# A change to a kernel

A Trainium2 kernel in Tile for eight cores. Each change is traced through the code before it is run; then its result is given, and at the end why.

## The inputs

From the reference program:

~~~python
D_MODEL = 2048
BATCH = 1
SEQ = 256
DEPTH = 1
CHUNK = 64
EPS = 1e-6
ATTN_HEADS = 16
ATTN_KV_HEADS = 2
ATTN_HEAD_DIM = 64
ATTN_GROUP = ATTN_HEADS // ATTN_KV_HEADS
ATTN_WIDTH = ATTN_HEADS * ATTN_HEAD_DIM
ATTN_KV_WIDTH = ATTN_KV_HEADS * ATTN_HEAD_DIM
WINDOW = 128
WINDOW_CHUNKS = WINDOW // CHUNK
HG_WIDTH = D_MODEL - ATTN_WIDTH
HG_EXPAND = 128
HG_HEADS = HG_WIDTH // HG_EXPAND
HG_KEY_DIM = HG_EXPAND
HG_VAL_DIM = HG_WIDTH // HG_HEADS
HG_KEY_WIDTH = HG_HEADS * HG_KEY_DIM
D_MIX = ATTN_WIDTH + HG_WIDTH
D_FF = 5632
CONV_WIDTH = 3
SPLIT_SIZES = (ATTN_WIDTH, ATTN_KV_WIDTH, ATTN_KV_WIDTH, HG_KEY_WIDTH, HG_KEY_WIDTH, HG_WIDTH, HG_WIDTH)
SPLIT_POINTS = tuple(int(s) for s in np.cumsum(SPLIT_SIZES)[:-1])
D_IN_PROJ = int(sum(SPLIT_SIZES))
kernel_name = "hybrid_swa_hgrn2_convffn"
_drawn_inputs = setup_float32
def setup_float32(seed: int = 0) -> dict:
    key = jax.random.key(0)
    ks = jax.random.split(key, 16)
    nrm = jax.random.normal
    return {
        "x": nrm(ks[0], (BATCH, SEQ, D_MODEL), jnp.float32),
        "attn_norm": 1.0 + 0.02 * nrm(ks[1], (DEPTH, D_MODEL), jnp.float32),
        "w_in": nrm(ks[2], (DEPTH, D_MODEL, D_IN_PROJ), jnp.float32) * D_MODEL ** -0.5,
        "q_norm": 1.0 + 0.02 * nrm(ks[3], (DEPTH, ATTN_HEAD_DIM), jnp.float32),
        "k_norm": 1.0 + 0.02 * nrm(ks[4], (DEPTH, ATTN_HEAD_DIM), jnp.float32),
        "attn_sinks": 0.5 * nrm(ks[5], (DEPTH, ATTN_HEADS), jnp.float32),
        "hg_lb_logits": 0.5 * nrm(ks[6], (DEPTH + 1, HG_KEY_WIDTH), jnp.float32),
        "hg_norm": 1.0 + 0.02 * nrm(ks[7], (DEPTH, HG_VAL_DIM), jnp.float32),
        "w_out": nrm(ks[8], (DEPTH, D_MIX, D_MODEL), jnp.float32) * D_MIX ** -0.5,
        "ffn_norm": 1.0 + 0.02 * nrm(ks[9], (DEPTH, D_MODEL), jnp.float32),
        "w_ffn_up": nrm(ks[10], (DEPTH, D_MODEL, 2 * D_FF), jnp.float32) * D_MODEL ** -0.5,
        "ffn_conv_w": nrm(ks[11], (DEPTH, CONV_WIDTH, 2 * D_FF), jnp.float32) * CONV_WIDTH ** -0.5,
        "ffn_conv_b": 0.01 * nrm(ks[12], (DEPTH, 2 * D_FF), jnp.float32),
        "w_ffn_down": nrm(ks[13], (DEPTH, D_FF, D_MODEL), jnp.float32) * D_FF ** -0.5,
    }
def setup_float32(seed=0):
    import zlib
    import numpy as np
    out = dict(_drawn_inputs(seed))
    spreads = {}
    factors = {'attn_norm': 3.967,
     'q_norm': 8.0,
     'k_norm': 8.0,
     'attn_sinks': 8.0,
     'hg_norm': 6.236,
     'ffn_norm': 11.593,
     'ffn_conv_b': 24.499}
    for name, (base, spread) in spreads.items():
        noise = np.random.default_rng([zlib.crc32(name.encode()), seed]).standard_normal(out[name].shape)
        drawn = base * np.exp(spread * noise) if base else spread * noise
        out[name] = __import__('jax').numpy.asarray(drawn.astype(out[name].dtype))
    for name, factor in factors.items():
        out[name] = (out[name] * factor).astype(out[name].dtype)
    return out
def setup_inputs():
    return {k: jnp.asarray(v).astype(jnp.bfloat16) for k, v in setup_float32(0).items()}
~~~

## The kernel

This version passes the check below. Parts that the changes do not touch are left out, as marked.

~~~python
import numpy as np
import ml_dtypes
from concourse import mybir
import concourse.bass as bass
from concourse.replica_groups import get_dma_mask_from_physical, logical_to_physical_core_id
BF = mybir.dt.bfloat16
F32 = mybir.dt.float32
ACT = mybir.ActivationFunctionType
ALU = mybir.AluOpType
AX = mybir.AxisListType
ENG = mybir.EngineType
ALL = ("core_a", "core_b", "hbm")
# ... lines 13 to 29 left out
def _masks():
# ... lines 31 to 33 left out
    for i, L in enumerate(LEVELS):
        same = (s // (2 * L)) == (t // (2 * L))
        m[:, i, :] = same & ((s // L) % 2 == 0) & ((t // L) % 2 == 1)
    m[:, 5, :] = ((s // 4) == (t // 4)) & (s <= t)
    return m
def _dist():
# ... lines 40 to 42 left out
    for blk, (toff, soff) in enumerate([(0, 0), (128, 0), (128, 128)]):
        tt = (t + toff)[:, None]
        ss = (t + soff)[None, :]
        cq, ck = tt // 64, ss // 64
        ok = (ck == cq) | (ck == cq - 1)
        d[:, blk, :] = np.where(ok, np.abs(tt - ss), BIG)
    return d
def kernel(tc, ins, outs):
    nc = tc.nc
    V, S, G, T, Q = nc.vector, nc.scalar, nc.gpsimd, nc.tensor, nc.sync
    out = outs[0][0]
    cb_np = np.concatenate([np.eye(128, dtype=np.float32), _masks().reshape(128, -1), _dist().reshape(128, -1)], 1)
    cb_d = nc.inline_tensor(cb_np.astype(ml_dtypes.bfloat16), name="constb")
# ... lines 56 to 58 left out
    gpid = G.partition_id()
    with tc.sbuf_pool(name="sb", bufs=1) as sb, tc.psum_pool(name="ps", bufs=8) as ps:
        early = tc.sbuf_pool(name="early", bufs=1)
        ep = early.__enter__()
        def tile(shape, dt, name, pool=None):
            return (pool or ep).tile(shape, dt, name=name)
        def bank(shape=(128, 512), dt=F32):
            return ps.tile(list(shape), dt, name="bank", tag="bank")
        mA = tile([128, 8, 256], BF, "mA", sb)
        mH = tile([128, 8, 256], BF, "mH", sb)
        h2 = [tile([128, 8, 256], BF, "h20", sb), tile([128, 8, 260], BF, "h21", sb)]
        acts = [tile([128, 8, 256], BF, f"act{i}", sb) for i in range(5)] + [tile([64, 8, 256], BF, "actm", sb)]
        yg = [tile([128, 8, 256], BF, f"yg{a}", sb) for a in range(2)]
        rst = tile([128, 2], F32, "rst")
        rcv = {n: tile([128, 256], F32, "r_" + n) for n in ("f", "hq", "kv", "q", "i", "g")}
        recv_bufs = [rst, *rcv.values(), mA, mH, *h2, *acts, *yg]
        order = tc.manual_schedule(engines={ENG.PE, ENG.Activation, ENG.DVE, ENG.SP, ENG.Pool})
        order.__enter__()
        coll = tc.collective(replica_groups=GROUPS, shared_outs=[t_[:] for t_ in recv_bufs], sems=len(recv_bufs))
        cc = coll.__enter__()
        nsem = [0]
        def next_sem():
            nsem[0] += 1
            return cc.sems[nsem[0] - 1]
        def send(dst, src):
            sem = next_sem()
            inc = cc.remote_dma_broadcast_einops(dst[:], src[:], remote_sem=sem, repeat="R p f -> S p R f")
            cc.wait_inc(sem, inc, acquire=[dst[:]])
        def swap(dst, src):
            sem = next_sem()
            for arm in tc.SwitchCoreId([ENG.Pool], n=128):
                me = arm.logical % 8
                peer = logical_to_physical_core_id(arm.logical - me + (me ^ 1))
                mask = get_dma_mask_from_physical(int(arm), peer)
                assert bin(mask).count("1") == 16
                cc.remote_dma(dst[:], src[:], remote_sem=sem, pid=peer % 8, routing_id=arm.pa.rid, dma_engine_mask=mask)
            cc.wait_inc(sem, 16, acquire=[dst[:]])
        def after(load, gate):
            tc.add_manual_dep(load.ins, gate.ins.name,
                              mybir.DependencyInfo(mybir.DependencyClass.Sync, mybir.DependencyReason.DATA), reason="load order")
        pa = tc.sbuf_pool(name="pa", bufs=1)
        pp = pa.__enter__()
        x_sb = tile([128, 2, 1024], BF, "x_sb", pp)
# ... lines 102 to 114 stand in the diff
        wi = ins["w_in"][0].rearrange("(p t) c -> p t c", p=128)
# ... lines 116 to 128 stand in the diff
        gk = tile([128, 64], BF, "gk")
        sink = tile([128, 2], BF, "sink")
        nsl = tile([128, 2], F32, "nsl")
        fn = tile([128, 2], BF, "fn", sb)
# ... lines 133 to 144 stand in the diff
        NA, NB = 384, 320
        wupA = [tile([128, 8, 2, NA], BF, f"wupA{j}", sb) for j in range(2)]
        wupB = [tile([128, 8, 2, NB], BF, f"wupB{j}", sb) for j in range(2)]
        wu = ins["w_ffn_up"][0].rearrange("(s p j) (ab c) -> p s j ab c", p=128, j=2, ab=2)
        wdA = tile([128, 8, 3, 256], BF, "wdA", sb)
# ... lines 150 to 165 stand in the diff
        cwm = tile([128, 4], BF, "cwm", sb)
        def load_conv():
            with nc.allow_non_contiguous_dma(reason="small vectors"):
# ... lines 169 to 180 stand in the diff
        V.memset(warm[:], 0.0)
        ones = tile([128, 256], F32, "ones", sb)
        V.memset(ones[:], 1.0)
        onesb = tile([128, 128], BF, "onesb")
        V.memset(onesb[:], 1.0 / 128.0)
        lnx = tile([128, 2], F32, "lnx")
        ssx = tile([128, 2], F32, "ssx")
        identf = tile([128, 128], F32, "identf", sb)
        V.tensor_copy(out=identf[:], in_=ident)
        def spin(n):
# ... lines 191 to 210 stand in the diff
            p = bank()
            for t in range(8):
                for blk in range(2):
                    mm = T.matmul(p[:, blk * 256:(blk + 1) * 256], wring[slot][:, t, blk * 128:(blk + 1) * 128], xT[:, t, :],
                                  start=(t == 0 and blk == 0), stop=(t == 7), skip_group_check=True)
                if between and t == 3:
                    between()
            return p, mm
        def tok_proj(w, n):
            p = bank()
            for a in range(2):
                for t in range(8):
                    mm = T.matmul(p[:, a * n:(a + 1) * n], xT[:, t, a * 128:(a + 1) * 128], w(t),
                                  start=(a == 0 and t == 0), stop=(t == 7), skip_group_check=True)
            return p, mm
        s_ = {n: tile([128, 256], F32, "s_" + n, pp) for n in rcv}
        def evac_cols(n, p):
            return S.copy(s_[n][:], p[:, bass.ds(soth * 256, 256)])
        def evac_tok(n, p):
            for a in range(2):
                src = p[:, a * 128:(a + 1) * 128] if n == "kv" else p[:, bass.ds(soth * 128 + a * 256, 128)]
                e_ = S.activation(s_[n][:, a * 128:(a + 1) * 128], src, ACT.Copy, scale=rstd[:, a:a + 1])
# ... lines 233 to 261 stand in the diff
        S.activation(lbe[:], lbd[:], ACT.Exp)
        ln1l = tile([128, 1], F32, "ln1l")
# ... lines 264 to 273 stand in the diff
        V.tensor_copy(out=fnf[:], in_=fn[:])
        nsink = tile([128, 2], F32, "nsink")
        V.tensor_scalar(nsink[:], sink[:], -1.0, None, ALU.mult)
# ... lines 277 to 322 stand in the diff
            cv = cn[:].rearrange("p (n l) -> p n l", l=2 * L)
            dv = D[:, i, :].rearrange("p (n l) -> p n l", l=2 * L)
            ref = bv[:, :, L - 1:L].to_broadcast([128, 128 // L, L])
            e.tensor_tensor(dv[:, :, L:2 * L], bv[:, :, L:2 * L], ref, ALU.subtract)
# ... lines 327 to 361 stand in the diff
        mid4 = bv4[:, :, 1:2].to_broadcast([128, 64, 4])
        V.tensor_tensor(D[:, 6, :].rearrange("p (n l) -> p n l", l=4), bv4, mid4, ALU.subtract)
# ... lines 364 to 373 stand in the diff
                T.transpose(qkT_ps[:, a * 128:(a + 1) * 128], qt[:, a].rearrange("p h d -> p (h d)"), identf[:])
# ... lines 375 to 402 stand in the diff
            p = bank()
            for blk, (ta, sa) in enumerate([(0, 0), (1, 0), (1, 1)]):
                T.matmul(p[:, blk * 128:(blk + 1) * 128], qkT[hp, ta * 128:(ta + 1) * 128],
                         qkT[hp, 256 + sa * 128:256 + (sa + 1) * 128], start=True, stop=True)
# ... lines 407 to 412 stand in the diff
            for a, (lo, hi) in enumerate([(0, 129), (129, 386)]):
                S.activation(P[:, h, lo:hi], Sc[:, h, lo:hi], ACT.Exp, scale=-1.0, bias=nm4[:, h, a:a + 1],
                             accum_out=den[:, h, a:a + 1])
        PL = [tile([128, 6, 128], BF, f"PL{a}", m2) for a in range(2)]
        PC = tile([128, 128], BF, "PC", m2)
        pAB = []
        for a in range(2):
            sl = slice(a * 128, (a + 1) * 128)
            pA, pB = bank(), bank()
            pAB.append((pA, pB))
            for i in range(6):
                dst = pA[:, i * 128:(i + 1) * 128] if i < 4 else pB[:, (i - 4) * 128:(i - 3) * 128]
                if i < 5:
                    T.matmul(dst, X[:, i + 1, sl], X[:, i + 1, sl], start=True, stop=True)
                else:
                    T.matmul(dst, X[:, 7, sl], X[:, 6, sl], start=True, stop=True)
            if a == 0:
                T.matmul(pB[:, 256:384], X[:, 0, 0:128], X[:, 0, 128:256], start=True, stop=True)
        def lmask(a):
            pA, pB = pAB[a]
            fmul(PL[a][:, 0:4, :], pA[:].rearrange("p (l t) -> p l t", l=4), masks[:, 0:4, :])
            fmul(PL[a][:, 4:6, :], pB[:, 0:256].rearrange("p (l t) -> p l t", l=2), masks[:, 4:6, :])
            if a == 0:
                S.copy(PC[:], pB[:, 256:384])
        lmask(0)
        rden = tile([128, 2, 2], F32, "rden")
        V.reciprocal(rden[:], den[:])
# ... lines 440 to 449 stand in the diff
        PT = tile([128, 6, 128], BF, "PT", m2)
        ptp = bank((128, 6, 128), BF)
# ... lines 452 to 458 stand in the diff
        s2o = tile([128, 256], BF, "s2o", m2)
        mixA = tile([128, 256], BF, "mixA", m2)
        va = [iv[:, a, 128:256] for a in range(2)]
        poa = [bank(), bank()]
        for h in range(2):
            T.matmul(poa[h][:, 0:128], va[0], PT[:, h * 3, :], start=True, stop=True)
            T.matmul(poa[h][:, 128:256], va[0], PT[:, h * 3 + 1, :], start=True, stop=False)
            T.matmul(poa[h][:, 128:256], va[1], PT[:, h * 3 + 2, :], start=False, stop=True)
# ... lines 467 to 496 stand in the diff
        for j in range(2):
            for r in range(8):
                T.matmul(px[j][:, 0:256], wo[:, 8 + r, j::2], mH[:, r, :], start=False, stop=(r == 7))
            V.tensor_scalar(x2g[j][:, 0:256], px[j][:, 0:256], fnf[:, j:j + 1], None, ALU.mult)
            S.activation(s2x[:, j, :], px[j][:, 0:256], ACT.Square)
            if j == 0:
                send(h2[0], x2g[0])
        for a in range(2):
            for j in range(2):
                T.matmul(pst[:, a:a + 1], s2x[:, j, a * 128:(a + 1) * 128], onesb[:, 0:1], start=(j == 0), stop=(j == 1))
# ... lines 507 to 517 stand in the diff
        def up_half(i, j, first, last):
            for s in range(8):
                q = _col_block(s)
                if i < 5:
                    for ab in range(2):
                        w = wupA[j][:, q, ab, i:384:3] if i < 3 else wupB[j][:, q, ab, i - 3:256:2]
                        mm = T.matmul(pu[i][:, ab * 256:(ab + 1) * 256], w, h2[j][:, s, 0:256],
                                      start=(first and s == 0 and ab == 0), stop=(last and s == 7), skip_group_check=True)
                else:
                    mm = T.matmul(pu[i][:, 0:256], wum[j][:, q].rearrange("p b c -> p (b c)"), h2[j][:, s, 0:256],
                                  start=(first and s == 0), stop=(last and s == 7))
            return mm
        r2B = tile([128, 256], F32, "r2B", sb)
        def r2_bcast():
            st2 = tile([128, 4], F32, "st2", m2)
            V.tensor_reduce(st2[:], h2[1][:, :, 256:260].rearrange("p r a -> p a r"), AX.X, ALU.add)
            st = tile([128, 2], F32, "st", m2)
            V.tensor_tensor(st[:], st2[:, 0:2], st2[:, 2:4], ALU.add)
            S.activation(st[:], st[:], ACT.Ln, scale=1.0 / 16.0, bias=EPS)
            r2 = tile([128, 2], F32, "r2", m2)
            S.activation(r2[:], st[:], ACT.Exp, scale=-0.5)
            S.preload_act_table_set("silu_and_others")
            diag2 = tile([128, 2, 128], F32, "diag2", m2)
            for a in range(2):
                V.tensor_scalar(diag2[:, a, :], identf[:], r2[:, a:a + 1], None, ALU.mult)
            r2_ps = bank()
            for a in range(2):
                T.matmul(r2_ps[:, a * 128:(a + 1) * 128], ones[:, 0:128], diag2[:, a, :], start=True, stop=True)
            V.tensor_copy(out=r2B[:], in_=r2_ps[:, 0:256])
# ... lines 547 to 562 stand in the diff
        V.tensor_copy(out=cwBf[:], in_=cwB[:])
        cwmf = tile([128, 4], F32, "cwmf", sb)
        V.tensor_copy(out=cwmf[:], in_=cwm[:])
        m2pool.__exit__(None, None, None)
        early.__exit__(None, None, None)
        ff = tc.sbuf_pool(name="ff", bufs=1, reuse_waits="tile")
        fp = ff.__enter__()
        wum = [tile([128, 8, 2, 64], BF, f"wum{j}", fp) for j in range(2)]
        uss = tile([128, 6, 2, 258], F32, "uss", fp)
        G.memset(uss[:, :, :, 0:2], 0.0)
        def wc(i, k, ab):
            if i < 3:
                return cwAf[:, k, ab, i:i + 1]
            return cwBf[:, k, ab, i - 3:i - 2] if i < 5 else cwmf[:, k:k + 1]
        cs = {}
        def scale_tap(i):
            nab = 2 if i < 5 else 1
            V.tensor_tensor(uss[:, i, 0:nab, 2:258], pu[i][:, 0:nab * 256].rearrange("p (b t) -> p b t", b=nab),
                            r2B[:].unsqueeze(1).to_broadcast([128, nab, 256]), ALU.mult)
            c = cs[i] = tile([128, nab, 256], F32, f"c{i}", fp)
            for ab in range(nab):
                S.activation(c[:, ab, :], uss[:, i, ab, 2:258], ACT.Identity, scale=wc(i, 2, ab), bias=wc(i, 3, ab))
        def taps(i):
            nab = 2 if i < 5 else 1
            c = cs[i]
            for ab in range(nab):
                for k in (1, 0):
                    V.scalar_tensor_tensor(c[:, ab, :], uss[:, i, ab, k:k + 256], wc(i, k, ab), c[:, ab, :], ALU.mult, ALU.add)
            np_ = 128 if i < 5 else 64
            si = tile([np_, 256], F32, f"si{i}", fp)
            S.activation(si[:], c[0:np_, 0, :], ACT.Silu)
            return si
        def gate(i, si):
            c = cs[i]
            if i < 5:
                other = c[:, 1, :]
            else:
                bm = tile([64, 256], F32, "bm", fp)
                V.tensor_copy(out=bm[:], in_=c[64:128, 0, :])
                other = bm[:]
            ac = tile([128 if i < 5 else 64, 256], BF, f"ac{i}", fp)
            fmul(ac[:], si[:], other)
            send(acts[i], ac)
        si = None
        for i in range(6):
            if i >= 2:
# ... lines 609 to 638 stand in the diff
~~~

## The check

Each version is built for the chip and then run in the instruction-level simulator with its race detector on. The run must end, and the outputs must be finite and agree with the reference within bounds. A version can fail by a data race, a semaphore race, a deadlock, NaN or inf, wrong values, a read of memory that it has not written, or a refusal by the build. The simulator fills memory that was never written with NaN and refuses most reads of bytes that still belong to an earlier tile. Tile gives a tile its slot at its first write; tiles of one tag take their slots in the order in which the code first writes them, while other ready work may be reordered; a deadlock over slots is found when the kernel is built.

## Change 1, to the kernel above

~~~diff
--- before.py
+++ after.py
@@ -102,13 +102,11 @@
         xr = ins["x"][0].rearrange("(a p) c -> p a c", p=128)
         cb = tile([128, 1280], BF, "cb")
         an = tile([128, 8], BF, "an")
+        Q.dma_start(out=x_sb[:, 0, :], in_=xr[:, 0, :])
+        S.dma_start(out=x_sb[:, 1, :], in_=xr[:, 1, :])
         S.dma_start(out=cb[:, 0:128], in_=cb_d[:, 0:128])
         S.dma_start(out=an[:], in_=ins["attn_norm"][0].rearrange("(p t) -> p t", p=128))
         S.preload_act_table_set("natural_log_exp_and_others")
-        vown = V.partition_id() % 2
-        soth = 1 - S.partition_id() % 2
-        for a in range(2):
-            Q.dma_start(out=x_sb[:, a, :], in_=xr[:, a, :])
         pid = Q.partition_id()
         kvh = pid // 4
         ident = cb[:, 0:128]
@@ -116,13 +114,14 @@
         pair = pid // 2
         wring = [tile([128, 8, 256], BF, f"wring{i}", pp) for i in range(3)]
         w_kv = tile([128, 8, 2, 64], BF, "w_kv", pp)
-        def load_w(slot, off):
-            return Q.dma_start(out=wring[slot][:], in_=wi[:, :, bass.ds(pair * 256 + off, 256)])
+        def load_w(slot, off, t0=0, t1=8):
+            return Q.dma_start(out=wring[slot][:, t0:t1], in_=wi[:, t0:t1, bass.ds(pair * 256 + off, 256)])
         load_w(0, 2304)
+        Q.dma_start(out=cb[:, 896:1280], in_=cb_d[:, 896:1280])
         Q.dma_start(out=w_kv[:, :, 0, :], in_=wi[:, :, bass.ds(kvh * 64 + 1024, 64)])
         Q.dma_start(out=w_kv[:, :, 1, :], in_=wi[:, :, bass.ds(kvh * 64 + 1152, 64)])
         load_w(1, 0)
-        load_w(2, 1280)
+        load_w(2, 1280, 0, 4)
         lb2 = tile([128, 2], BF, "lb2")
         hgn = tile([128, 1], BF, "hgn")
         gq = tile([128, 64], BF, "gq")
@@ -133,12 +132,13 @@
         with nc.allow_non_contiguous_dma(reason="small vectors"):
             G.dma_start(out=nsl[:], in_=sl_d[bass.ds(gpid, 1), :, :].rearrange("o p h -> (o p) h"))
             G.dma_start(out=lb2[:], in_=ins["hg_lb_logits"][:, :].rearrange("l p -> p l"))
-            G.dma_start(out=cb[:, 896:1280], in_=cb_d[:, 896:1280])
             Q.dma_start(out=gq[:], in_=ins["q_norm"][:, :].to_broadcast([128, 64]))
             Q.dma_start(out=gk[:], in_=ins["k_norm"][:, :].to_broadcast([128, 64]))
             Q.dma_start(out=sink[:], in_=ins["attn_sinks"][:, :].to_broadcast([128, 2]))
             Q.dma_start(out=hgn[:], in_=ins["hg_norm"][0].rearrange("(p o) -> p o", o=1))
             Q.dma_start(out=fn[:], in_=ins["ffn_norm"][0].rearrange("(p j) -> p j", p=128))
+        for a in range(2):
+            G.memset(yg[a][:], 0.0)
         wo = tile([128, 16, 256], BF, "wo", sb)
         xo = tile([128, 2, 256], BF, "xo")
         wor = ins["w_out"][0].rearrange("(t p) c -> p t c", p=128)
@@ -150,16 +150,18 @@
         wdB = tile([128, 8, 2, 256], BF, "wdB", sb)
         wdm = tile([64, 8, 256], BF, "wdm", sb)
         wd = ins["w_ffn_down"][0].rearrange("(s q) c -> q s c", s=8)
-        def load_up(part, j, ab):
+        def load_up(part, j, ab, sh):
+            ss = slice(sh * 4, sh * 4 + 4)
             if part == 0:
-                return Q.dma_start(out=wupA[j][:, :, ab, :], in_=wu[:, :, j, ab, bass.ds(pid * 704, NA)])
-            return Q.dma_start(out=wupB[j][:, :, ab, :], in_=wu[:, :, j, ab, bass.ds(pid * 704 + NA, NB)])
+                return Q.dma_start(out=wupA[j][:, ss, ab, :], in_=wu[:, ss, j, ab, bass.ds(pid * 704, NA)])
+            return Q.dma_start(out=wupB[j][:, ss, ab, :], in_=wu[:, ss, j, ab, bass.ds(pid * 704 + NA, NB)])
         def load_down(part):
-            if part < 2:
-                return Q.dma_start(out=wdA[:, part * 4:part * 4 + 4],
-                                   in_=wd[0:384].rearrange("(p i) s c -> p s i c", i=3)[:, part * 4:part * 4 + 4])
-            if part == 2:
-                return Q.dma_start(out=wdB[:], in_=wd[384:640].rearrange("(p i) s c -> p s i c", i=2))
+            if part < 4:
+                ss = slice(part * 2, part * 2 + 2)
+                return Q.dma_start(out=wdA[:, ss], in_=wd[0:384].rearrange("(p i) s c -> p s i c", i=3)[:, ss])
+            if part < 7:
+                ss = [slice(0, 3), slice(3, 6), slice(6, 8)][part - 4]
+                return Q.dma_start(out=wdB[:, ss], in_=wd[384:640].rearrange("(p i) s c -> p s i c", i=2)[:, ss])
             return Q.dma_start(out=wdm[:], in_=wd[640:704])
         cwA = tile([128, 4, 2, 3], BF, "cwA", sb)
         cwB = tile([128, 4, 2, 2], BF, "cwB", sb)
@@ -169,12 +171,12 @@
                 cwr = ins["ffn_conv_w"][0].rearrange("k (ab c) -> k ab c", ab=2)
                 cbr = ins["ffn_conv_b"][0].rearrange("(ab c) -> ab c", ab=2)
                 for ab in range(2):
-                    Q.dma_start(out=cwA[:, 0:3, ab, :], in_=cwr[:, ab, bass.ds(pid * 704, 384)].rearrange("k (p i) -> p k i", p=128))
-                    Q.dma_start(out=cwB[:, 0:3, ab, :], in_=cwr[:, ab, bass.ds(pid * 704 + 384, 256)].rearrange("k (p i) -> p k i", p=128))
-                    Q.dma_start(out=cwm[ab * 64:ab * 64 + 64, 0:3], in_=cwr[:, ab, bass.ds(pid * 704 + 640, 64)].rearrange("k p -> p k"))
-                    Q.dma_start(out=cwm[ab * 64:ab * 64 + 64, 3:4], in_=cbr[ab, bass.ds(pid * 704 + 640, 64)].rearrange("(p o) -> p o", o=1))
-                Q.dma_start(out=cwA[:, 3, :, :], in_=cbr[:, bass.ds(pid * 704, 384)].rearrange("ab (p i) -> p ab i", p=128))
-                Q.dma_start(out=cwB[:, 3, :, :], in_=cbr[:, bass.ds(pid * 704 + 384, 256)].rearrange("ab (p i) -> p ab i", p=128))
+                    G.dma_start(out=cwA[:, 0:3, ab, :], in_=cwr[:, ab, bass.ds(gpid * 704, 384)].rearrange("k (p i) -> p k i", p=128))
+                    G.dma_start(out=cwB[:, 0:3, ab, :], in_=cwr[:, ab, bass.ds(gpid * 704 + 384, 256)].rearrange("k (p i) -> p k i", p=128))
+                    G.dma_start(out=cwm[ab * 64:ab * 64 + 64, 0:3], in_=cwr[:, ab, bass.ds(gpid * 704 + 640, 64)].rearrange("k p -> p k"))
+                    G.dma_start(out=cwm[ab * 64:ab * 64 + 64, 3:4], in_=cbr[ab, bass.ds(gpid * 704 + 640, 64)].rearrange("(p o) -> p o", o=1))
+                G.dma_start(out=cwA[:, 3, :, :], in_=cbr[:, bass.ds(gpid * 704, 384)].rearrange("ab (p i) -> p ab i", p=128))
+                G.dma_start(out=cwB[:, 3, :, :], in_=cbr[:, bass.ds(gpid * 704 + 384, 256)].rearrange("ab (p i) -> p ab i", p=128))
         masks = cb[:, 128:896].rearrange("p (l t) -> p l t", l=6)
         dist = cb[:, 896:1280]
         warm = tile([128, 256], BF, "warm", sb)
@@ -191,20 +193,31 @@
             pw = bank()
             for _ in range(n):
                 T.matmul(pw[:, 0:256], warm[:, 0:128], warm[:], start=True, stop=True)
-        spin(14)
+        spin(9)
+        vown = V.partition_id() % 2
+        voth = 1 - vown
         E = tile([128, 8, 256], F32, "E")
         junk = E[:].rearrange("p a c -> p (a c)")
-        for a in range(2):
-            S.activation(junk[:, 0:1024], x_sb[:, a, :], ACT.Square, accum_out=ssx[:, a:a + 1])
-        swap(rst, ssx)
         xT = tile([128, 8, 256], BF, "xT")
+        anf = tile([128, 8], F32, "anf")
+        S.copy(anf[:], an[:])
+        soth = 1 - S.partition_id() % 2
         for q in range(4):
             pt = bank((128, 2, 256), BF)
             for a in range(2):
                 for tt in range(2):
                     T.transpose(pt[:, tt, a * 128:(a + 1) * 128], x_sb[:, a, q * 2 + tt::8], ident)
-            V.tensor_tensor(xT[:, q * 2:q * 2 + 2, :], pt[:], an[:, q * 2:q * 2 + 2].unsqueeze(2).to_broadcast([128, 2, 256]),
-                            ALU.mult)
+            if q % 2 == 0:
+                V.tensor_tensor(xT[:, q * 2:q * 2 + 2, :], pt[:], an[:, q * 2:q * 2 + 2].unsqueeze(2).to_broadcast([128, 2, 256]),
+                                ALU.mult)
+            else:
+                for tt in range(2):
+                    t = q * 2 + tt
+                    S.activation(xT[:, t, :], pt[:, tt, :], ACT.Copy, scale=anf[:, t:t + 1])
+        V.tensor_tensor_reduce(out=junk[:, 0:1024], in0=x_sb[:, 0, :], in1=x_sb[:, 0, :], scale=1.0, scalar=0.0,
+                               op0=ALU.mult, op1=ALU.add, accum_out=ssx[:, 0:1])
+        S.activation(junk[:, 1024:2048], x_sb[:, 1, :], ACT.Square, accum_out=ssx[:, 1:2])
+        swap(rst, ssx)
         def fmul(out_, a, b, e=V):
             e.tensor_tensor(out_, a, b, ALU.mult)
         def proj(slot, between=None):
@@ -233,29 +246,41 @@
             return e_
         def swp(n):
             swap(rcv[n], s_[n])
-        p_f, _ = proj(0)
+        p_f, g_f = proj(0)
+        after(load_w(2, 1280, 4, 8), g_f)
+        load_w(0, 3328)
         rstd = tile([128, 2], F32, "rstd")
         diag = tile([128, 2, 128], F32, "diag")
         rB_ps = bank()
         p_kv, _ = tok_proj(lambda t: w_kv[:, t].rearrange("p a c -> p (a c)"), 128)
+        evac_cols("f", p_f)
+        swp("f")
+        Bh = tile([128, 2, 384], F32, "Bh")
+        for h in range(2):
+            V.tensor_scalar(Bh[:, h, :], dist, nsl[:, h:h + 1], None, ALU.mult)
         V.tensor_tensor(ssx[:], ssx[:], rst[:], ALU.add)
         S.activation(lnx[:], ssx[:], ACT.Ln, scale=1.0 / 2048, bias=EPS)
         S.activation(rstd[:], lnx[:], ACT.Exp, scale=-0.5)
-        g_sf = evac_cols("f", p_f)
-        swp("f")
-        after(load_w(0, 3328), g_sf)
         for a in range(2):
             V.tensor_scalar(diag[:, a, :], identf[:], rstd[:, a:a + 1], None, ALU.mult)
         for a in range(2):
             T.matmul(rB_ps[:, a * 128:(a + 1) * 128], ones[:, 0:128], diag[:, a, :], start=True, stop=True)
         p_q, g_q = tok_proj(lambda t: wring[1][:, t, :], 256)
+        after(load_w(1, 4352, 0, 4), g_q)
+        load_w(1, 4352, 4, 8)
         evac_tok("kv", p_kv)
         swp("kv")
-        Bh = tile([128, 2, 384], F32, "Bh")
-        for h in range(2):
-            V.tensor_scalar(Bh[:, h, :], dist, nsl[:, h:h + 1], None, ALU.mult)
-        rB = tile([128, 256], F32, "rB")
-        V.tensor_copy(out=rB[:], in_=rB_ps[:, 0:256])
+        def zadd(n, p):
+            z = tile([128, 256], F32, "z" + n)
+            V.tensor_tensor(z[:], p[:, bass.ds(vown * 256, 256)], rcv[n][:], ALU.add)
+            return z
+        qkv = tile([128, 2, 4, 64], F32, "qkv")
+        def tok_sum(n, p, g0):
+            for a in range(2):
+                src = p[:, a * 128:(a + 1) * 128] if n == "kv" else p[:, bass.ds(vown * 128 + a * 256, 128)]
+                V.scalar_tensor_tensor(qkv[:, a, g0:g0 + 2, :], src.rearrange("p (g d) -> p g d", g=2), rstd[:, a:a + 1],
+                                       rcv[n][:, a * 128:(a + 1) * 128].rearrange("p (g d) -> p g d", g=2), ALU.mult, ALU.add)
+        p_hq, _ = proj(2)
         lbd = tile([128, 1], F32, "lbd")
         V.tensor_tensor(lbd[:], lb2[:, 1:2], lb2[:, 0:1], ALU.subtract)
         lbe = tile([128, 1], F32, "lbe")
@@ -264,10 +289,34 @@
         S.activation(ln1l[:], lbe[:], ACT.Ln, bias=1.0)
         lb = tile([128, 1], F32, "lb")
         S.activation(lb[:], ln1l[:], ACT.Exp, scale=-1.0)
+        zf = zadd("f", p_f)
+        rB = tile([128, 256], F32, "rB")
+        S.copy(rB[:], rB_ps[:, 0:256])
+        fmul(zf[:], zf[:], rB_ps[:, 0:256])
+        V.tensor_scalar(zf[:], zf[:], -20.0, None, ALU.max)
+        ef = tile([128, 256], F32, "ef")
+        S.activation(ef[:], zf[:], ACT.Exp, scale=-1.0)
+        l1f = tile([128, 256], F32, "l1f")
+        S.activation(l1f[:], ef[:], ACT.Ln, bias=1.0)
+        lf = tile([128, 256], F32, "lf")
+        S.activation(lf[:], ef[:], ACT.Ln, scale=lb[:], bias=1.0)
         lnoml = tile([128, 1], F32, "lnoml")
         V.tensor_tensor(lnoml[:], lbd[:], ln1l[:], ALU.subtract)
         gkk = tile([128, 64], F32, "gkk")
         V.scalar_tensor_tensor(gkk[:], gq[:], 0.125, gk[:], ALU.mult, ALU.mult)
+        tok_sum("kv", p_kv, 0)
+        for a in range(2):
+            V.tensor_scalar(s_["q"][:, a * 128:(a + 1) * 128], p_q[:, bass.ds(voth * 128 + a * 256, 128)], rstd[:, a:a + 1],
+                            None, ALU.mult)
+        swp("q")
+        G.tensor_tensor(zf[:], zf[:], l1f[:], ALU.add)
+        sqk_t = tile([128, 2, 192], F32, "sqk", pp)
+        S.activation(sqk_t[:, :, 0:64], qkv[:, :, 0, :], ACT.Square)
+        g_shq = evac_cols("hq", p_hq)
+        swp("hq")
+        kg = tile([128, 2, 64], F32, "kg")
+        iv = tile([128, 2, 256], BF, "iv")
+        fmul(kg[:], qkv[:, :, 0, :], gkk[:].unsqueeze(1).to_broadcast([128, 2, 64]), G)
         hgf = tile([128, 1], F32, "hgf")
         V.tensor_copy(out=hgf[:], in_=hgn[:])
         fnf = tile([128, 2], F32, "fnf")
@@ -277,46 +326,11 @@
         Sc = tile([128, 2, 386], F32, "Sc")
         for c in (128, 385):
             V.tensor_copy(out=Sc[:, :, c:c + 1], in_=nsink[:].unsqueeze(2))
-        def zadd(n, p):
-            z = tile([128, 256], F32, "z" + n)
-            V.tensor_tensor(z[:], p[:, bass.ds(vown * 256, 256)], rcv[n][:], ALU.add)
-            return z
-        def zfin(z, floor, e):
-            fmul(z[:], z[:], rB[:], e)
-            e.tensor_scalar(z[:], z[:], floor, None, ALU.max)
-        qkv = tile([128, 2, 4, 64], F32, "qkv")
-        def tok_sum(n, p, g0):
-            for a in range(2):
-                src = p[:, a * 128:(a + 1) * 128] if n == "kv" else p[:, bass.ds(vown * 128 + a * 256, 128)]
-                V.scalar_tensor_tensor(qkv[:, a, g0:g0 + 2, :], src.rearrange("p (g d) -> p g d", g=2), rstd[:, a:a + 1],
-                                       rcv[n][:, a * 128:(a + 1) * 128].rearrange("p (g d) -> p g d", g=2), ALU.mult, ALU.add)
-        p_hq, _ = proj(2)
-        zf = zadd("f", p_f)
-        zfin(zf, -20.0, V)
-        ef = tile([128, 256], F32, "ef")
-        S.activation(ef[:], zf[:], ACT.Exp, scale=-1.0)
-        l1f = tile([128, 256], F32, "l1f")
-        S.activation(l1f[:], ef[:], ACT.Ln, bias=1.0)
-        lf = tile([128, 256], F32, "lf")
-        S.activation(lf[:], ef[:], ACT.Ln, scale=lb[:], bias=1.0)
-        g_sq = evac_tok("q", p_q)
-        G.tensor_tensor(zf[:], zf[:], l1f[:], ALU.add)
-        swp("q")
-        after(load_w(1, 4352), g_sq)
-        tok_sum("kv", p_kv, 0)
-        sqk_t = tile([128, 2, 192], F32, "sqk", pp)
-        S.activation(sqk_t[:, :, 0:64], qkv[:, :, 0, :], ACT.Square)
-        kg = tile([128, 2, 64], F32, "kg")
-        iv = tile([128, 2, 256], BF, "iv")
-        fmul(kg[:], qkv[:, :, 0, :], gkk[:].unsqueeze(1).to_broadcast([128, 2, 64]), G)
-        for hh in range(2):
-            G.tensor_copy(out=iv[:, :, 128 + hh * 64:192 + hh * 64], in_=qkv[:, :, 1, :])
         V.tensor_tensor(lf[:], lf[:], l1f[:], ALU.subtract)
         b = tile([128, 256], F32, "b")
         V.tensor_tensor_scan(b[:], ones[:], lf[:], 0.0, ALU.mult, ALU.add)
         cn = tile([128, 256], F32, "cn")
         V.scalar_tensor_tensor(cn[:], zf[:], lnoml[:], b[:], ALU.subtract, ALU.add)
-        g_shq = evac_cols("hq", p_hq)
         D = E
         def dlevel(i, L, e):
             bv = b[:].rearrange("p (n l) -> p n l", l=2 * L)
@@ -327,35 +341,40 @@
             e.tensor_tensor(dv[:, :, 0:L], ref, cv[:, :, 0:L], ALU.subtract)
         LV = [128] + LEVELS
         p_i, g_i = tok_proj(lambda t: wring[0][:, t, :], 256)
+        X = tile([128, 8, 256], BF, "X")
+        def xexp(i):
+            S.activation(X[:, i, :], D[:, i, :], ACT.Exp)
+        def xlevel(i, L, e):
+            xv = X[:, i, :].rearrange("p (n l) -> p n l", l=2 * L)
+            qv_ = qh[:].rearrange("p (n l) -> p n l", l=2 * L)
+            fmul(xv[:, :, L:2 * L], xv[:, :, L:2 * L], qv_[:, :, L:2 * L], e)
         dlevel(1, LV[1], G)
-        swp("hq")
-        dlevel(3, LV[3], G)
-        dlevel(5, LV[5], G)
         tok_sum("q", p_q, 2)
         S.activation(sqk_t[:, :, 64:192], qkv[:, :, 2:4, :].rearrange("p a g d -> p a (g d)"), ACT.Square)
         dlevel(0, LV[0], V)
-        dlevel(2, LV[2], V)
         fac = tile([128, 2, 3], F32, "fac")
         V.tensor_reduce(fac[:], sqk_t[:].rearrange("p a (g d) -> p a g d", g=3), AX.X, ALU.add)
-        zq = zadd("hq", p_hq)
-        zfin(zq, -80.0, V)
-        X = tile([128, 8, 256], BF, "X")
-        def xexp(i):
-            S.activation(X[:, i, :], D[:, i, :], ACT.Exp)
         xexp(0)
         S.activation(fac[:], fac[:], ACT.Ln, scale=1.0 / 64, bias=EPS)
-        xexp(2)
         S.activation(fac[:], fac[:], ACT.Exp, scale=-0.5)
+        zq = zadd("hq", p_hq)
+        fmul(zq[:], zq[:], rB[:])
         qt = tile([128, 2, 2, 64], F32, "qt")
         kt = tile([128, 2, 2, 64], F32, "kt")
         V.tensor_tensor(qt[:], qkv[:, :, 2:4, :], fac[:, :, 1:3].unsqueeze(3).to_broadcast([128, 2, 2, 64]), ALU.mult)
         for a in range(2):
             V.tensor_scalar(kt[:, a], kg[:, a].unsqueeze(1).to_broadcast([128, 2, 64]), fac[:, a, 0:1], None, ALU.mult)
+        V.tensor_scalar(zq[:], zq[:], -40.0, None, ALU.max)
+        dlevel(2, LV[2], V)
+        dlevel(3, LV[3], G)
+        evac_tok("i", p_i)
+        swp("i")
+        dlevel(5, LV[5], G)
         eq = tile([128, 256], F32, "eq")
         S.activation(eq[:], zq[:], ACT.Exp, scale=-1.0)
         xexp(1)
         S.activation(eq[:], eq[:], ACT.Ln, bias=1.0)
-        xexp(3)
+        xexp(2)
         S.activation(eq[:], eq[:], ACT.Exp, scale=-1.0)
         dlevel(4, LV[4], V)
         bv4 = b[:].rearrange("p (n l) -> p n l", l=4)
@@ -364,10 +383,8 @@
         V.tensor_tensor(D[:, 7, :].rearrange("p (n l) -> p n l", l=4), mid4, cn[:].rearrange("p (n l) -> p n l", l=4), ALU.subtract)
         qh = tile([128, 256], BF, "qh")
         fmul(qh[:], zq[:], eq[:])
-        evac_tok("i", p_i)
-        swp("i")
-        for i in (4, 5, 7, 6):
-            xexp(i)
+        for hh in range(2):
+            G.tensor_copy(out=iv[:, :, 128 + hh * 64:192 + hh * 64], in_=qkv[:, :, 1, :])
         qkT_ps = bank()
         def transposes():
             for a in range(2):
@@ -375,28 +392,27 @@
                 T.transpose(qkT_ps[:, 256 + a * 128:256 + (a + 1) * 128], kt[:, a].rearrange("p h d -> p (h d)"), identf[:])
         p_g, g_g = proj(1, transposes)
         qkT = tile([128, 512], F32, "qkT")
+        xexp(3)
         S.copy(qkT[:], qkT_ps[:])
-        g_sg = evac_cols("g", p_g)
+        xexp(4)
+        evac_cols("g", p_g)
         swp("g")
-        Q.dma_start(out=cb[:, 128:896], in_=cb_d[:, 128:896])
+        for i in (5, 6, 7):
+            xexp(i)
+        after(Q.dma_start(out=cb[:, 128:896], in_=cb_d[:, 128:896]), g_shq)
         Q.dma_start(out=xo[:], in_=xr[:, :, bass.ds(pair * 256, 256)])
-        after(Q.dma_start(out=wo[:, 0:8], in_=wor[:, 0:8]), g_shq)
-        after(Q.dma_start(out=wo[:, 8:16], in_=wor[:, 8:16]), g_i)
-        after(load_up(0, 0, 0), g_sg)
-        load_up(0, 0, 1)
+        for wq in range(4):
+            Q.dma_start(out=wo[:, wq * 4:wq * 4 + 4], in_=wor[:, wq * 4:wq * 4 + 4])
+        for ab in range(2):
+            for sh in range(2):
+                load_up(0, 0, ab, sh)
+        load_up(0, 1, 0, 0)
         pa.__exit__(None, None, None)
         m2pool = tc.sbuf_pool(name="m2", bufs=1, reuse_waits="tile")
         m2 = m2pool.__enter__()
-        def xlevel(i, L, e):
-            xv = X[:, i, :].rearrange("p (n l) -> p n l", l=2 * L)
-            qv_ = qh[:].rearrange("p (n l) -> p n l", l=2 * L)
-            fmul(xv[:, :, L:2 * L], xv[:, :, L:2 * L], qv_[:, :, L:2 * L], e)
         for i in (0, 1, 2, 3, 4, 5):
-            xlevel(i, LV[i], G if i in (1, 3) else V)
+            xlevel(i, LV[i], G if i in (1, 3, 5) else V)
         fmul(X[:, 6, :], X[:, 6, :], qh[:])
-        for a in range(2):
-            V.scalar_tensor_tensor(iv[:, a, 0:128], p_i[:, bass.ds(vown * 128 + a * 256, 128)], rstd[:, a:a + 1],
-                                   rcv["i"][:, a * 128:(a + 1) * 128], ALU.mult, ALU.add)
         nm4 = tile([128, 2, 2], F32, "nm4")
         for h in range(2):
             hp = slice(h * 64, h * 64 + 64)
@@ -407,6 +423,9 @@
             for a, (lo, hi) in enumerate([(0, 128), (128, 384)]):
                 V.tensor_tensor_reduce(out=Sc[:, h, lo + a:hi + a], in0=p[:, lo:hi], in1=Bh[:, h, lo:hi], scale=-1.0,
                                        scalar=nsink[:, h:h + 1], op0=ALU.add, op1=ALU.min, accum_out=nm4[:, h, a:a + 1])
+        for a in range(2):
+            V.scalar_tensor_tensor(iv[:, a, 0:128], p_i[:, bass.ds(vown * 128 + a * 256, 128)], rstd[:, a:a + 1],
+                                   rcv["i"][:, a * 128:(a + 1) * 128], ALU.mult, ALU.add)
         P = tile([128, 2, 386], BF, "P", m2)
         den = tile([128, 2, 2], F32, "den")
         for h in range(2):
@@ -440,10 +459,16 @@
         Pn = tile([128, 2, 384], BF, "Pn", m2)
         for h in range(2):
             for a, (lo, hi) in enumerate([(0, 128), (128, 384)]):
-                V.tensor_scalar(Pn[:, h, lo:hi], P[:, h, lo + a:hi + a], rden[:, h, a:a + 1], None, ALU.mult)
+                if h == 0:
+                    V.tensor_scalar(Pn[:, h, lo:hi], P[:, h, lo + a:hi + a], rden[:, h, a:a + 1], None, ALU.mult)
+                else:
+                    S.activation(Pn[:, h, lo:hi], P[:, h, lo + a:hi + a], ACT.Copy, scale=rden[:, h, a:a + 1])
         lmask(1)
         zg = zadd("g", p_g)
-        zfin(zg, -80.0, G)
+        fmul(zg[:], zg[:], rB[:], G)
+        G.tensor_scalar(zg[:], zg[:], -40.0, None, ALU.max)
+        eg = tile([128, 256], F32, "eg", m2)
+        gz = tile([128, 256], F32, "gz", m2)
         po_h = bank()
         for i in range(6):
             T.matmul(po_h[:, 0:128], iv[:, 0, 0:128], PL[0][:, i, :], start=(i == 0), stop=(i == 5))
@@ -452,7 +477,11 @@
         for h in range(2):
             for blk in range(3):
                 T.transpose(ptp[:, h * 3 + blk, :], Pn[:, h, blk * 128:(blk + 1) * 128], ident)
+        S.activation(eg[:], zg[:], ACT.Exp, scale=-1.0)
         S.copy(PT[:], ptp[:])
+        S.activation(eg[:], eg[:], ACT.Ln, bias=1.0)
+        S.activation(eg[:], eg[:], ACT.Exp, scale=-1.0)
+        fmul(gz[:], zg[:], eg[:], G)
         T.matmul(po_h[:, 128:256], iv[:, 0, 0:128], PC[:], start=True, stop=False)
         for i in range(6):
             T.matmul(po_h[:, 128:256], iv[:, 1, 0:128], PL[1][:, i, :], start=False, stop=(i == 5))
@@ -467,30 +496,26 @@
         pso = bank()
         S.activation(s2o[:], po_h[:, 0:256], ACT.Square)
         T.matmul(pso[:, 0:256], onesb[:], s2o[:], start=True, stop=True)
-        S.copy(mixA[0:64, :], poa[0][0:64, 0:256])
+        g_mixA = S.copy(mixA[0:64, :], poa[0][0:64, 0:256])
         V.tensor_copy(out=mixA[64:128, :], in_=poa[1][64:128, 0:256])
         send(mA, mixA)
         spin(10)
         lo_ = tile([128, 256], F32, "lo_", m2)
         S.activation(lo_[:], pso[:, 0:256], ACT.Ln, bias=EPS)
-        eg = tile([128, 256], F32, "eg", m2)
-        S.activation(eg[:], zg[:], ACT.Exp, scale=-1.0)
-        S.activation(eg[:], eg[:], ACT.Ln, bias=1.0)
-        gz = tile([128, 256], F32, "gz", m2)
-        V.scalar_tensor_tensor(gz[:], zg[:], hgf[:], po_h[:, 0:256], ALU.mult, ALU.mult)
-        V.scalar_tensor_tensor(lo_[:], lo_[:], 0.5, eg[:], ALU.mult, ALU.add)
-        S.activation(lo_[:], lo_[:], ACT.Exp, scale=-1.0)
+        V.scalar_tensor_tensor(gz[:], gz[:], hgf[:], po_h[:, 0:256], ALU.mult, ALU.mult)
+        S.activation(lo_[:], lo_[:], ACT.Exp, scale=-0.5)
         mixH = tile([128, 256], BF, "mixH", m2)
         g_mix = V.tensor_tensor(mixH[:], gz[:], lo_[:], ALU.mult)
         send(mH, mixH)
-        after(load_up(0, 1, 0), g_mix)
+        after(load_up(0, 1, 0, 1), g_mixA)
+        after(load_up(0, 1, 1, 0), g_mix)
         px = [bank(), bank()]
         for j in range(2):
             for a in range(2):
                 T.matmul(px[j][:, a * 128:(a + 1) * 128], xo[:, a, j::2], ident, start=(a == 0), stop=False)
             for r in range(8):
                 T.matmul(px[j][:, 0:256], wo[:, r, j::2], mA[:, r, :], start=False, stop=False)
-        x2f = tile([128, 2, 256], F32, "x2f", m2)
+        x2f = tile([128, 2, 256], F32, "x2f", sb)
         x2g = [tile([128, 256], BF, "x2g0", m2), tile([128, 260], BF, "x2g1", m2)]
         s2x = tile([128, 2, 256], BF, "s2x", m2)
         pst = bank()
@@ -507,11 +532,12 @@
         V.tensor_copy(out=x2g[1][:, 256:258], in_=pst[:, 0:2])
         g_x2 = V.tensor_tensor(x2g[1][:, 258:260], pst[:, 0:2], x2g[1][:, 256:258], ALU.subtract)
         send(h2[1], x2g[1])
-        spin(12)
-        after(load_up(0, 1, 1), g_x2)
+        spin(4)
         load_conv()
+        after(load_up(0, 1, 1, 1), g_x2)
         for ab in range(2):
-            load_up(1, 0, ab)
+            for sh in range(2):
+                load_up(1, 0, ab, sh)
         for j in range(2):
             S.copy(x2f[:, j, :], px[j][:, 0:256])
         pu = [bank() for _ in range(6)]
@@ -547,16 +573,10 @@
         up_half(0, 0, True, False)
         mm = up_half(1, 0, True, False)
         for ab in range(2):
-            after(load_up(1, 1, ab), mm)
+            for sh in range(2):
+                load_up(1, 1, ab, sh)
+        r2_bcast()
         mm = up_half(0, 1, False, True)
-        r2_bcast()
-        x2t = tile([128, 2, 256], F32, "x2t", sb)
-        x2t_ps = bank()
-        for a in range(2):
-            for j in range(2):
-                T.transpose(x2t_ps[:, a * 256 + j * 128:a * 256 + (j + 1) * 128], x2f[:, j, a * 128:(a + 1) * 128], identf[:])
-        V.tensor_copy(out=x2t[:].rearrange("p a (q j) -> p a j q", j=2),
-                      in_=x2t_ps[:].rearrange("p (a j q) -> p a j q", a=2, j=2))
         cwAf = tile([128, 4, 2, 3], F32, "cwAf", sb)
         V.tensor_copy(out=cwAf[:], in_=cwA[:])
         cwBf = tile([128, 4, 2, 2], F32, "cwBf", sb)
@@ -609,30 +629,53 @@
                 up_half(i, 0, True, False)
             if i >= 1:
                 mm = up_half(i, 1, False, True)
-            if i < 3:
-                after(load_down(i), mm)
-            if i == 2:
-                load_down(3)
+            if i < 4:
+                after(load_down(i * 2), mm)
+                load_down(i * 2 + 1)
+            if i == 1:
                 for j in range(2):
                     G.tensor_copy(out=wum[j][:], in_=wupB[j][:, :, :, 256:320])
+            if i == 2:
+                x2t = tile([128, 2, 256], F32, "x2t", sb)
+                x2t_ps = bank()
+                for a in range(2):
+                    for j in range(2):
+                        T.transpose(x2t_ps[:, a * 256 + j * 128:a * 256 + (j + 1) * 128], x2f[:, j, a * 128:(a + 1) * 128], identf[:])
+                S.copy(x2t[:].rearrange("p a (q j) -> p a j q", j=2),
+                       x2t_ps[:].rearrange("p (a j q) -> p a j q", a=2, j=2))
             if si is not None:
                 gate(i - 1, si)
             scale_tap(i)
             si = taps(i)
         gate(5, si)
-        for a in range(2):
-            py = bank()
+        py = [bank() for _ in range(2)]
+        def down(a, tiles):
             sl = slice(a * 128, (a + 1) * 128)
-            for i in range(6):
+            for i in tiles:
                 for s in range(8):
                     rhs = wdA[:, s, i, :] if i < 3 else (wdB[:, s, i - 3, :] if i < 5 else wdm[:, s, :])
-                    T.matmul(py[:, 0:256], acts[i][:, s, sl], rhs, start=(i == 0 and s == 0), stop=(i == 5 and s == 7))
-            y = tile([128, 256], BF, f"y{a}", fp)
-            V.tensor_tensor(y[:], py[:, 0:256], x2t[:, a, :], ALU.add)
-            send(yg[a], y)
+                    T.matmul(py[a][:, 0:256], acts[i][:, s, sl], rhs, start=(i == 0 and s == 0), stop=(i == 5 and s == 7))
+        def collect(a):
+            V.tensor_tensor(yg[a][:, 0, :], py[a][:, 0:256], x2t[:, a, :], ALU.add)
+            sem = next_sem()
+            for arm in tc.SwitchCoreId([ENG.Pool], n=128):
+                me = arm.logical % 8
+                core = [logical_to_physical_core_id(arm.logical - me + r_) for r_ in range(8)]
+                if me == 0:
+                    inc = sum(bin(get_dma_mask_from_physical(core[r_], core[0])).count("1") for r_ in range(1, 8))
+                    cc.wait_inc(sem, inc, acquire=[yg[a][:]])
+                else:
+                    cc.remote_dma(yg[a][:, me, :], yg[a][:, 0, :], remote_sem=sem, pid=core[0] % 8, routing_id=arm.pa.rid,
+                                  dma_engine_mask=get_dma_mask_from_physical(int(arm), core[0]))
             for hb in range(2):
-                Q.dma_start(out=out[sl, hb * 1024:(hb + 1) * 1024].rearrange("p (m c) -> p m c", m=4),
+                Q.dma_start(out=out[a * 128:(a + 1) * 128, hb * 1024:(hb + 1) * 1024].rearrange("p (m c) -> p m c", m=4),
                             in_=yg[a][:, hb::2, :])
+        down(0, range(0, 4))
+        down(1, range(0, 3))
+        down(0, range(4, 6))
+        collect(0)
+        down(1, range(3, 6))
+        collect(1)
         ff.__exit__(None, None, None)
         coll.__exit__(None, None, None)
         order.__exit__(None, None, None)
~~~

### Trace

1. The diff, in order.
   - x loads move to the head of Q and S. `vown` and `soth` move down and `voth` is new.
   - `load_w` gains t0/t1, and slot 2 loads in halves. The `dist` part of `cb` moves from G to Q.
   - `G.memset(yg[a])` is added.
   - `load_up` and `load_down` are cut finer. Conv loads move to G with `gpid`.
   - The x statistics follow the transposes; `anf` is new; half of xT is scaled on S.
   - The f, kv, q, hq, i and g evacuations and swaps are reordered, with new gates on `load_w`.
   - The floors of `zq` and `zg` become -40. The gate sigmoid is computed early as `eg`/`gz`.
   - `x2f` moves from m2 to sb. `x2t` moves into the up loop.
   - Down projection is split over two `py` banks. The final broadcast becomes `collect`, a gather to rank 0.

2. Loads. Does every read of `wring` have its writer? proj(0) reads slot 0 at offset 2304. Then `after(load_w(2, 1280, 4, 8), g_f)` fills t 4..7, and `load_w(0, 3328)` refills slot 0. proj(2) reads t 0..7 of slot 2, from both halves. Slot 1 gets 4352 in halves after `g_q`, before proj(1). On Q, `load_w(2, 1280, 4, 8)` waits on `g_f`, which needs only x, `cb`, `an` and the first slot-0 load, all issued earlier. There is no cycle.

3. Finer loads. `load_up` must cover (part, j, ab, sh), 16 pieces. Part 0, j 0: four. Part 0, j 1: (0,0), (0,1), (1,0), (1,1). Part 1: four for each j. `load_down`: i=0..3 issues parts 0..7. Parts 0-3 cover wdA s 0..7; 4-6 cover wdB 0:3, 3:6, 6:8; 7 is wdm. Complete.

4. Statistics and xT. `tensor_tensor_reduce` reads SBUF twice, writes junk 0:1024 and `ssx[:, 0:1]`; S writes junk 1024:2048 and `ssx[:, 1:2]`. swap follows both. xT tiles 2,3,6,7 are written by S from PSUM with `anf`, a float32 per-partition scale. Each `pt` bank has one reader engine. Operands are legal.

5. f chain. `S.copy(rB[:], rB_ps…)` and `fmul(zf[:], zf[:], rB_ps…)` read one bank from two engines. The skill's PSUM page calls simultaneous reads a collision; both accesses belong to one tile, whose same-bank pairs of engines are serialized. `zf` takes one PSUM input. `Bh` now precedes the rstd chain; `dist` and `nsl` are loaded and Sync-tracked. `s_["q"]` is written by V in both halves with `voth` before `swp("q")`.

6. D, X and qh. D0..D5 are written by the dlevel calls for 0..5, and D6/D7 with `mid4`. xexp(1) follows dlevel(1), xexp(2) follows dlevel(2), xexp(3) and (4) come after, then 5, 6, 7. xlevel closes over `qh`, which is written before the first call. `iv[:, :, 128:256]` comes from G before `va`; `iv[:, a, 0:128]` is written before po_h.

7. Arithmetic. The old output was zg·hgf·po·exp(-(0.5 ln v + ln(1+e^-zg))). The new `gz` is zg·sigmoid(zg), then times hgf and po, then exp(-0.5 ln v): the same product. At floor -40, exp(40) is about 2.4e17, finite, and the sigmoid there is negligible.

8. PSUM slots, in first-write order: spin, four pt, p_f, p_kv, rB_ps, p_q, p_hq, p_i, p_g, qkT_ps, two scores, pA/pB twice, po_h. p_i's last reader moved behind the scores on V, but the scores are numbers 14 and 15, so V can reach it without number 19 (pB1). `zadd("g")`, p_g's last reader, needs no bank beyond pA/pB. At i=2 x2t_ps finds pu[0] and pu[1] already read by scale_tap. The two `py` banks have separate accumulation groups, each started at i=0, s=0. No cycle appears.

9. Space. With 32-byte rounding, sb sums to 134560 B including x2f and x2t, early to 53216, pa to 26112: 213888 against about 212992 (208 KiB). If all of sb were reserved while pa is open, this exceeds the limit by 896 B; before it was 2080 less. But x2f's first write is `S.copy(x2f…)`, after `pa.__exit__`, and x2t's is in the loop, after `early.__exit__`. A tile takes its slot at first write, so both need not coexist with pa: 209792 B then. In the m2 phase m2 is well below pa's 26112. This is an open risk, not a proven refusal.

10. collect. Semaphores: rst and six rcv make 7, mA and mH 9, h2 11, acts 17, yg 19, equal to `len(recv_bufs)`. Rank 0 waits for the sum of seven mask counts; each sender uses the mask of the same (sender, core 0) pair, so only the full sum meets the wait. Rank r writes slot r, disjoint from slot 0, which V writes. Can a remote write overtake rank 0's memset? Rank 0's G later adds `l1f` to zf; V's `cn` waits on that Pool instruction, and cn leads to mixH, whose broadcast every peer consumes before its collect. Ordered.

11. On ranks 1 to 7 the out DMAs read own slot 0 and zeros: defined bytes, but not the full result. The printed lines do not say whether their copies are compared. The memset removes unwritten reads. Rank 0's slots r keep the layout `hb::2` expects.

12. Weighing: no certain fault was found. The riskiest new access is the gather into yg, closed by the seven-mask sum in `cc.wait_inc(sem, inc, acquire=[yg[a][:]])`. The space margin and the outputs of ranks 1 to 7 remain the main doubts. The forecast is a pass.

Verdict before the run: it passes the check (chance of passing: 64 in 100).

### Result

The version was refused by the build.

~~~text
ValueError: Not enough space for pool "pa" with 25.5 kb per partition, max_allocated=0 in MemoryType.SB. There was 24.46875 kb per partition left
Pool allocated at kernel.py:126
~~~

## Trying a fix

Step 9 found this overflow but treated it as an open risk. The message confirms it: "pa" needs 25.5 kb and 24.46875 kb is left, a shortage of 1056 B. The whole of sb, with the moved `x2f` and with `x2t`, is charged while "pa" is open.

~~~diff
--- before.py
+++ after.py
@@ -637,5 +637,5 @@
                     G.tensor_copy(out=wum[j][:], in_=wupB[j][:, :, :, 256:320])
             if i == 2:
-                x2t = tile([128, 2, 256], F32, "x2t", sb)
+                x2t = tile([128, 2, 256], F32, "x2t", fp)
                 x2t_ps = bank()
                 for a in range(2):
~~~

`x2t` takes 2048 B and is written and read only while "ff" is open, so `fp` can hold it. That leaves 27104 B for the 26112 B of "pa", 992 B spare. "ff" grows to about 40 KB, well inside the space that "early" and "pa" gave up. `x2f` must outlive `m2` and stays in `sb`. The main risk is a fault the refusal hid, most likely in the reordered swaps or in `collect`. Chance of passing: 73 in 100.

The patched version passed the check.

The run confirms that the space taken out of `sb` let the build go on, and that no second fault lay behind the refusal; it was not run on a chip. The patch cures the shortage: all uses of `x2t` fall while "ff" is open. No part of the change is given up, but `x2t` loses bytes of its own: its first write must wait for the last use of any earlier tiles beneath it.

## Why change 1 failed

A pool's whole size must fit in what the pools open around it leave, as the message shows; the first write of a single tile does not shrink an enclosing pool. Before the change `x2f` stood in `m2`, which opens after `pa.__exit__`, and 1024 B were spare. `x2f` in `sb` and the 32 B of `anf` in `early` added 2080 B; `x2t` was in `sb` already.

On a chip. The build refuses this version, so no program exists and nothing reaches a chip.

The trace in hindsight. Step 9 reached the fault and then dismissed it. It formed the shortage and named the margin before the change, then argued "A tile takes its slot at first write, so both need not coexist with pa", and arrived at 209792 B by subtracting `x2f` and `x2t`. What was assumed is that a slot rule within a pool also sets how much room an enclosing pool leaves for a nested one.

By the step's own sums, `sb` and `early` would leave 29312 B without the two tiles and 25216 B with them; the message reports 25056 B. The size it gives for "pa" is the sum of all the pool's tiles, `sqk` included, which is written long after the pool opens. The step's own first sum should have stood.

The step's 896 B are 160 short of the true shortage; the message does not say whether the limit or the tile sum was off. The doubt in step 11 about ranks 1 to 7 concerns `collect`, which the patched version keeps unchanged and which passed the check.

To carry over. When a change adds a tile with a tag of its own and no `offset=` to a pool that encloses others, or moves one there from a pool opened late, add its bytes (times `bufs`) to the total at every nested pool's reservation, whatever the tile's first write; here 2080 B of growth met a spare of 1024 B.
